# A change to a kernel

A Trainium2 kernel in Tile for eight cores. Each change is traced through the code before it is run; then its result is given, and at the end why.

## The inputs

From the reference program:

~~~python
D_MODEL = 1024
BATCH = 1
SEQ = 512
DEPTH = 2
MLA_HEADS = 8
MLA_NOPE = 64
MLA_ROPE = 32
MLA_V = 64
Q_LORA = 384
KV_LORA = 256
ROPE_BASE = 10000.0
DSA_HEADS = 8
DSA_DIM = 64
IDX_HEADS = 8
IDX_DIM = 32
TOPK_MAX = 256
D_MIX = MLA_HEADS * MLA_V + DSA_HEADS * DSA_DIM
N_EXPERTS = 16
N_GROUPS = 4
EXPERTS_PER_GROUP = N_EXPERTS // N_GROUPS
TOP_K_EXPERTS = 2
GROUP_SCORE_K = 2
D_FF_EXPERT = 512
ALPHA = (2.0 * DEPTH) ** 0.25
BETA = (8.0 * DEPTH) ** -0.25
Q_BLOCK = 128
LN_EPS = 1e-5
RMS_EPS = 1e-6
SPLIT_SIZES = (Q_LORA, KV_LORA, MLA_ROPE, DSA_HEADS * DSA_DIM, DSA_DIM, DSA_DIM,
               IDX_HEADS * IDX_DIM, IDX_DIM, IDX_HEADS)
SPLIT_POINTS = tuple(int(v) for v in np.cumsum(SPLIT_SIZES)[:-1])
IN_COLS = int(sum(SPLIT_SIZES))
DSA_V_START = int(sum(SPLIT_SIZES[:5]))
kernel_name = 'hybrid_mla_dsa_grouped_moe_deepnorm'
_drawn_inputs = setup_float32
def setup_float32(seed: int = 0) -> dict:
    key = jax.random.key(0)
    ks = jax.random.split(key, 20)
    f32 = jnp.float32
    nrm = lambda k, shape, s: jax.random.normal(k, shape, f32) * s
    col_scale = np.ones((IN_COLS,), np.float32)
    col_scale[DSA_V_START:DSA_V_START + DSA_DIM] = BETA
    w_in = nrm(ks[1], (DEPTH, D_MODEL, IN_COLS), D_MODEL ** -0.5) * jnp.asarray(col_scale)
    return {
        'x': jax.random.normal(ks[0], (BATCH, SEQ, D_MODEL), f32),
        'w_in': w_in,
        'q_norm_g': 1.0 + nrm(ks[2], (DEPTH, Q_LORA), 0.02),
        'w_q_up': nrm(ks[3], (DEPTH, Q_LORA, MLA_HEADS * (MLA_NOPE + MLA_ROPE)), Q_LORA ** -0.5),
        'kv_norm_g': 1.0 + nrm(ks[4], (DEPTH, KV_LORA), 0.02),
        'w_uk': nrm(ks[5], (DEPTH, KV_LORA, MLA_HEADS * MLA_NOPE), KV_LORA ** -0.5),
        'w_uv': nrm(ks[6], (DEPTH, KV_LORA, MLA_HEADS * MLA_V), BETA * KV_LORA ** -0.5),
        'w_o': nrm(ks[7], (DEPTH, D_MIX, D_MODEL), BETA * D_MIX ** -0.5),
        'ln1_g': 1.0 + nrm(ks[8], (DEPTH, D_MODEL), 0.02),
        'ln1_b': nrm(ks[9], (DEPTH, D_MODEL), 0.02),
        'router_w': nrm(ks[10], (D_MODEL, N_EXPERTS), D_MODEL ** -0.5),
        'router_bias': nrm(ks[11], (N_EXPERTS,), 0.01),
        'w_gate': nrm(ks[12], (DEPTH, N_EXPERTS, D_MODEL, D_FF_EXPERT), BETA * D_MODEL ** -0.5),
        'w_up': nrm(ks[13], (DEPTH, N_EXPERTS, D_MODEL, D_FF_EXPERT), BETA * D_MODEL ** -0.5),
        'w_down': nrm(ks[14], (DEPTH, N_EXPERTS, D_FF_EXPERT, D_MODEL), BETA * D_FF_EXPERT ** -0.5),
        'ln2_g': 1.0 + nrm(ks[15], (DEPTH, D_MODEL), 0.02),
        'ln2_b': nrm(ks[16], (DEPTH, D_MODEL), 0.02),
    }
def setup_float32(seed=0):
    import zlib
    import numpy as np
    out = dict(_drawn_inputs(seed))
    spreads = {}
    factors = {'q_norm_g': 8.0, 'kv_norm_g': 8.0, 'router_bias': 3.895}
    for name, (base, spread) in spreads.items():
        noise = np.random.default_rng([zlib.crc32(name.encode()), seed]).standard_normal(out[name].shape)
        drawn = base * np.exp(spread * noise) if base else spread * noise
        out[name] = __import__('jax').numpy.asarray(drawn.astype(out[name].dtype))
    for name, factor in factors.items():
        out[name] = (out[name] * factor).astype(out[name].dtype)
    return out
def setup_inputs():
    return {k: jnp.asarray(v).astype(jnp.bfloat16) for k, v in setup_float32(0).items()}
~~~

## The kernel

This version passes the check below. Parts that the changes do not touch are left out, as marked.

~~~python
import numpy as np
import ml_dtypes
import concourse.bass as bass
from concourse import mybir
BF = mybir.dt.bfloat16
F16 = mybir.dt.float16
F32 = mybir.dt.float32
AF = mybir.ActivationFunctionType
OP = mybir.AluOpType
AX = mybir.AxisListType
HAND = {mybir.EngineType.PE, mybir.EngineType.DVE, mybir.EngineType.Activation}
GROUPS = [list(range(8))]
DEPTH = 2
ALPHA = (2.0 * DEPTH) ** 0.25
NEG = -1.0e30
SLOTS = (0, 128, 256, 384)
CORES = ("core_a", "core_b", "hbm")
def input_shard_spec():
    return {
        "w_gate": (None, CORES, None, None),
        "w_up": (None, CORES, None, None),
        "w_down": (None, CORES, None, None),
    }
def _consts():
# ... lines 25 to 33 left out
    for r in range(8):
# ... lines 35 to 37 left out
        C = np.concatenate([c, c], 0)
        S = np.concatenate([-s, s], 0)
# ... lines 40 to 70 left out
    p2 = np.zeros((128, 256), np.float32)
# ... lines 72 to 75 left out
def kernel(tc, ins, outs):
# ... lines 77 to 79 left out
    cf_d = nc.inline_tensor(cf_np, name="c_f32")
    cb_d = nc.inline_tensor(cb_np, name="c_bf")
    cp_d = nc.inline_tensor(cp_np, name="c_pay")
    cg_d = nc.inline_tensor(cg_np, name="c_g")
    p2_d = nc.inline_tensor(p2_np, name="c_p2")
    pid = nc.sync.partition_id()
    ds = bass.ds
    V, A, G, PE = nc.vector, nc.scalar, nc.gpsimd, nc.tensor
    with tc.sbuf_pool(name="cst", bufs=1) as cst, tc.sbuf_pool(name="wts", bufs=1) as wp, \
# ... lines 89 to 92 left out
        def T(shape, dtype, name, pool=ap, bufs=1):
            tag = share.get(name, name)
            if tag not in full:
                return pool.tile(shape, dtype, name=name, tag=tag, bufs=bufs)
            fs, fd = full[tag]
            t = pool.tile(fs, fd, name=name, tag=tag, bufs=bufs)
            n = int(np.prod(shape[1:]))
            v = t[0:shape[0], :]
            if fd != dtype:
                v = v.bitcast(dtype)
            v = v[:, 0:n]
            if len(shape) == 3:
                v = v.rearrange("p (a b) -> p a b", a=shape[1])
            elif len(shape) == 4:
                v = v.rearrange("p (a b c) -> p a b c", a=shape[1], b=shape[2])
            return v
        turn = [0]
        def B(i):
            return pp.tile([128, 512], F32, name="bank%d" % i, tag="bank%d" % i, bufs=1)
        def P(name=None, dtype=F32, bufs=2):
            if name is None:
                turn[0] = (turn[0] + 1) % 5
                return B(turn[0])
            return pp.tile([128, 512 if dtype == F32 else 1024], dtype, name=name, tag=name, bufs=bufs)
        xb = T([128, 512], BF, "xb")
        xv = ins["x"][0].rearrange("(j r) f -> j (r f)", r=8)
        for hh in range(2):
            nc.sync.dma_start(out=xb[64 * hh:64 * hh + 64, :], in_=xv[:, ds(pid * 1024 + 512 * hh, 512)])
        cg = T([128, 2112], F16, "cg", cst)
        nc.scalar.dma_start(out=cg[:, 0:128], in_=cg_d[:, 0:128])
        cf = T([128, 384], F32, "cf", cst)
        nc.sync.dma_start(out=cf[:], in_=cf_d[ds(pid * 128, 128), :])
        cb = T([128, 128], BF, "cb", cst)
        nc.sync.dma_start(out=cb[64:128, :], in_=cb_d[ds(pid * 64, 64), :])
        pay = T([128, 64], F16, "pay", cst)
        payk = T([128, 320], F16, "payk", cst)
        nc.sync.dma_start(out=pay[:, 0:64], in_=cp_d[ds(pid * 128, 128), 0:64])
        V.memset(payk[:, 256:320], 0.0)
        p2 = T([128, 256], F32, "p2", cst)
        nc.sync.dma_start(out=p2[:], in_=p2_d[:, :])
        nc.scalar.dma_start(out=cg[:, 128:2112], in_=cg_d[:, 128:2112])
        ident = cg[:, 0:128]
        identb = T([128, 128], BF, "identb", cst)
        V.tensor_copy(identb[:], ident)
        onehot = cg[:, 128:640]
        triu = cg[:, 1152:1280]
        ones16 = cg[:, 1280:1408]
        iota1 = cg[:, 1408:1536]
        ident2 = cg[:, 1536:1600]
        pair = p2[:, 0:128]
        ones32 = p2[:, 128:256]
        eps = T([128, 2], F32, "eps", cst)
        V.memset(eps[:, 0:1], 1e-5)
        V.memset(eps[:, 1:2], 1e-6)
        vpay = T([64, 320], F16, "vpay", cst)
        V.memset(vpay[:], 1.0)
        dqT = T([128, 512], F16, "dqT", cst)
        V.tensor_copy(dqT[:], cg[:, 640:1152])
        W = {}
        WCH = ((1184, 1608), (384, 672), (0, 384), (672, 1184))
        def gate(dst, dep):
            if dep is not None:
                for _ in range(len(dst.shape) - 2):
                    dep = dep.unsqueeze(1)
                G.tensor_copy(dst, dep.broadcast_to(list(dst.shape)))
        def load_gq(l):
            gq = T([128, 5], BF, "gq", wp, 2)
            nc.sync.dma_start(out=gq[:, 0:3], in_=ins["q_norm_g"][l].rearrange("(k p) -> p k", p=128))
            nc.sync.dma_start(out=gq[:, 3:5], in_=ins["kv_norm_g"][l].rearrange("(k p) -> p k", p=128))
            W.setdefault(l, {})["gq"] = gq
        def load_ln(l, dep):
            lnp = T([128, 4, 512], BF, "lnp", wp, 2)
            gate(lnp[0:1, :, 0:1], dep)
            gate(lnp[64:65, :, 0:1], dep)
            for i, nm in enumerate(("ln1_g", "ln1_b", "ln2_g", "ln2_b")):
                for hh in range(2):
                    nc.sync.dma_start(out=lnp[64 * hh:64 * hh + 64, i, :],
                                      in_=ins[nm][l, 512 * hh:512 * hh + 512].partition_broadcast(64))
            W[l]["lnp"] = lnp
        def load_win(l, dep, chunks):
            w = W.setdefault(l, {})
            wi = ins["w_in"][l].rearrange("(k p) c -> p k c", p=128)
            if 0 in chunks:
                w["win"] = T([128, 8, 1608], BF, "win", wp)
            for ch in chunks:
                a, b = WCH[ch]
                gate(w["win"][0:1, 0:8:4, a:a + 1], dep)
                for k in range(0, 8, 4):
                    nc.sync.dma_start(out=w["win"][:, k:k + 4, a:b], in_=wi[:, k:k + 4, a:b])
        def load_mat(l, nm, key, shape, dep):
            t = T(shape, BF, nm, wp)
            gate(t[0:1, 0, 0:1], dep)
            nc.sync.dma_start(out=t[:], in_=ins[key][l].rearrange("(k p) c -> p k c", p=128))
            W[l][nm] = t
        def load_wo(l, dep):
            wo = T([128, 8, 1024], BF, "wo", wp)
            wov = ins["w_o"][l].rearrange("(k p) c -> p k c", p=128)
            gate(wo[0:1, 0:8:2, 0:1], dep)
            for k in range(4):
                nc.sync.dma_start(out=wo[:, 2 * k:2 * k + 2, :], in_=wov[:, 2 * k:2 * k + 2, :])
            W[l]["wo"] = wo
        def load_moe(l, dep):
            wg = T([128, 2, 8, 512], BF, "wg", wp)
            wu = T([128, 2, 8, 512], BF, "wu", wp)
            wd = T([128, 2, 4, 1024], BF, "wd", wp)
            gate(wg[0:1, :, 0:8:4, 0:1], dep)
            gate(wu[0:1, :, 0:8:4, 0:1], dep)
            gate(wd[0:1, :, 0:4:2, 0:1], dep)
            for e in range(2):
                for kk in range(2):
                    sl = slice(4 * kk, 4 * kk + 4)
                    nc.sync.dma_start(out=wg[:, e, sl, :], in_=ins["w_gate"][l, e].rearrange("(k p) c -> p k c", p=128)[:, sl, :])
                    nc.sync.dma_start(out=wu[:, e, sl, :], in_=ins["w_up"][l, e].rearrange("(k p) c -> p k c", p=128)[:, sl, :])
                for kk in range(2):
                    sl = slice(2 * kk, 2 * kk + 2)
                    nc.sync.dma_start(out=wd[:, e, sl, :], in_=ins["w_down"][l, e].rearrange("(k p) c -> p k c", p=128)[:, sl, :])
            W[l].update(wg=wg, wu=wu, wd=wd)
        rw = T([128, 8, 16], BF, "rw", cst)
        rb = T([64, 16], BF, "rb", cst)
        load_gq(0)
        load_win(0, None, (0, 2))
        def transpose4(src, dtype):
            ps = P("t", dtype, 2)
            for b in range(4):
                PE.transpose(ps[:, 128 * b:128 * b + 128], src[:, 128 * b:128 * b + 128],
                             identb[:] if dtype == BF else ident)
            xt = T([128, 4, 128], dtype, "xT%s" % ("b" if dtype == BF else "h"), bufs=2)
            V.tensor_copy(xt[:].rearrange("p b c -> p (b c)"), ps[:, 0:512])
            return xt
        def xk(xt, k):
            return xt[:, k % 4, 64 * (k // 4):64 * (k // 4) + 64]
        LNEXP = "natural_log_exp_and_others"
        A.preload_act_table_set(LNEXP)
        def rstd_from(ps_ap, n, name):
            r = T([128, 64], F32, name + "_r")
            A.activation(r[:], ps_ap, AF.Ln, bias=eps[:, 1:2], scale=1.0 / n)
            A.activation(r[:], r[:], AF.Exp, scale=-0.5)
            return r
        def add_resid(ps, resid, start, stop):
            for i in range(2):
                PE.matmul(ps, cg[:, 1856 + 128 * i:1984 + 128 * i], resid, start=(start and i == 0), stop=(stop and i == 1),
                          skip_group_check=True)
        def layernorm(z, w, which, odt=F16):
            st = T([128, 6], F32, "st")
# ... lines 237 to 253 left out
        def ahq(t_ap):
            return t_ap.rearrange("p (a h q) -> p h a q", a=4, h=8)
        def hj(t_ap, nh=8):
            return t_ap.rearrange("p (h a q) -> p h a q", h=nh, a=4)
        def keyview(KT, p0, p1, off, c0, c1):
            b = off // 64
            return KT[p0:p1, 4 * b + c0:4 * b + c1].rearrange("p c R q -> p (c R q)")
# ... lines 261 to 279 left out
        def attention(l, xt, resid):
# ... lines 281 to 283 left out
            G.tensor_copy(gq[:], w["gq"][:])
            pdk = B(0)
            for k in range(8):
                PE.matmul(pdk[0:64, 0:64], win[:, k, 1184:1248], xk(xt, k), start=(k == 0), stop=(k == 7))
            for k in range(8):
                PE.matmul(pdk[64:96, 0:64], win[:, k, 1568:1600], xk(xt, k), start=(k == 0), stop=(k == 7))
            A.activation(pay[0:96, 0:64], pdk[0:96, 0:64], AF.Copy)
            KD = T([128, 4, 8, 16], F16, "KD")
            with tc.collective(replica_groups=GROUPS, shared_outs=[KD[:]], sems=1) as cc:
                inc = cc.remote_dma_broadcast_einops(KD[:], pay[:].rearrange("p (x q) -> p x q", q=16), remote_sem=cc.sems[0],
                                                     repeat="R p x q -> S p x R q")
                cc.wait_inc(cc.sems[0], inc, acquire=[KD[:]])
            after_k(l, KD)
            pik = B(1)
            for k in range(8):
                PE.matmul(pik[0:64, 0:64], xk(xt, k), win[:, k, 1248:1312], start=(k == 0), stop=(k == 7))
            for k in range(8):
                PE.matmul(pik[0:64, 64:72], xk(xt, k), win[:, k, 1600:1608], start=(k == 0), stop=(k == 7))
            piq = B(2)
            for m in range(2):
                for k in range(8):
                    PE.matmul(piq[:, 64 * m:64 * m + 64], win[:, k, 1312 + 128 * m:1440 + 128 * m], xk(xt, k),
                              start=(k == 0), stop=(k == 7))
            iwc = T([128, 4], F32, "iwc")
            iwv = pik[0:64, 64:72].rearrange("p (g two) -> p two g", two=2)
            V.tensor_copy(iwc[0:64, :], iwv[:, 0, :])
            V.tensor_copy(iwc[64:128, :], iwv[:, 1, :])
            iqT = T([128, 8, 64], F16, "iqT")
            iqv = iqT[64:96].rearrange("p (m h) j -> p m h j", m=2)
            for h4 in range(4):
                src = piq[32 * h4:32 * h4 + 32, 0:128].rearrange("p (m j) -> p m j", m=2)
                if h4 >= 2:
                    A.activation(iqv[:, :, h4, :], src, AF.Copy)
                else:
                    V.tensor_copy(iqv[:, :, h4, :], src)
            A.activation(vpay[:, 256:320], pik[0:64, 0:64], AF.Copy)
            wsel = T([128, 4, 64], F16, "wsel")
            for g in range(4):
                G.tensor_scalar(wsel[:, g, :], ident2, iwc[:, g:g + 1], None, op0=OP.mult)
            rel = T([128, 4, 512], F16, "rel")
            for g in range(4):
                pd = B((3, 4, 5, 0)[g])
                PE.matmul(pd[:], iqT[64:96, 2 * g:2 * g + 2, :], keyview(KD, 64, 96, 0, 0, 4), start=True, stop=True)
                if g % 2:
                    A.activation(rel[:, g, :], pd[:], AF.Relu)
                else:
                    V.tensor_scalar(rel[:, g, :], pd[:], 0.0, None, op0=OP.max)
            pqa = B(1)
            for m in range(3):
                for k in range(8):
                    PE.matmul(pqa[:, 64 * m:64 * m + 64], win[:, k, 128 * m:128 * m + 128], xk(xt, k),
                              start=(k == 0), stop=(k == 7))
            sqq = T([128, 192], F32, "sqq")
            A.activation(sqq[:], pqa[:, 0:192], AF.Square)
            psc = B(2)
            for hf in range(2):
                for g in range(4):
                    PE.matmul(psc[64 * hf:64 * hf + 64, 0:256], wsel[:, g, :],
                              rel[:, g].rearrange("p (c R q) -> p c R q", c=4, R=8)[:, :, 4 * hf:4 * hf + 4, :],
                              start=(g == 0), stop=(g == 3))
            sc0 = T([128, 256], F32, "sc0")
            V.tensor_tensor(sc0[:], psc[:, 0:256], cf[:, 128:384], op=OP.add)
            lst = T([128, 129], F32, "lst")
            G.memset(lst[:, 0:1], 3.0e38)
            def rounds():
                cur = sc0
                for i in range(16):
                    V.max(lst[:, 1 + 8 * i:9 + 8 * i], cur[:])
                    if i < 15:
                        nxt = T([128, 256], F32, "scw%d" % (i % 2))
                        V.match_replace(nxt[:], lst[:, 1 + 8 * i:9 + 8 * i], cur[:], -3.0e38)
                        cur = nxt
                    yield
            rit = rounds()
            def adv(n):
                for _ in range(n):
                    next(rit, None)
            pss = P("t", F32, 2)
            for m2 in range(3):
                PE.matmul(pss[:, 0:64], ones32, sqq[:, 64 * m2:64 * m2 + 64], start=(m2 == 0), stop=(m2 == 2))
            rq = rstd_from(pss[:, 0:64], 384, "rq")
            krsw = T([128, 8, 32], BF, "krsw", wp)
            G.tensor_copy(krsw[:, :, 0:16], w["win"][:, :, 656:672])
            G.tensor_copy(krsw[:, :, 16:32], w["win"][:, :, 640:656])
            pkv = B(3)
            for t in range(2):
                for k in range(8):
                    PE.matmul(pkv[:, 64 * t:64 * t + 64], win[:, k, 384 + 128 * t:512 + 128 * t], xk(xt, k),
                              start=(k == 0), stop=(k == 7))
            sq = T([128, 128], F32, "sqk")
            A.activation(sq[:], pkv[:, 0:128], AF.Square)
            pkr = B(4)
            for k in range(8):
                PE.matmul(pkr[64:96, 0:64], win[:, k, 640:672], xk(xt, k), start=(k == 0), stop=(k == 7))
            for k in range(8):
                PE.matmul(pkr[96:128, 0:64], krsw[:, k, :], xk(xt, k), start=(k == 0), stop=(k == 7))
            pss2 = P("t", F32, 2)
            for t in range(2):
                PE.matmul(pss2[:, 0:64], ones32, sq[:, 64 * t:64 * t + 64], start=(t == 0), stop=(t == 1))
            kr = T([128, 64], F32, "kr")
            V.tensor_tensor(kr[64:128, :], pkr[64:128, 0:64], cf[64:128, 0:64], op=OP.mult)
            adv(1)
            q32 = T([128, 192], F32, "q32")
            for m in range(3):
                V.scalar_tensor_tensor(q32[:, 64 * m:64 * m + 64], pqa[:, 64 * m:64 * m + 64], gq[:, m:m + 1], rq[:],
                                       op0=OP.mult, op1=OP.mult)
            qn = T([128, 2, 192], F16, "qn")
            A.activation(qn[:, 0, :], q32[:], AF.Copy)
            rk = rstd_from(pss2[:, 0:64], 256, "rk")
            adv(1)
            V.tensor_tensor(qn[:, 1, :], q32[:], qn[:, 0, :], op=OP.subtract)
            adv(1)
            if l == 0:
                prep_weights(0)
            pqu = B(0)
            for h in range(8):
                for s in range(2):
                    for m in range(3):
                        PE.matmul(pqu[:, 64 * h:64 * h + 64], w["wq8"][:, m, h, :], qn[:, s, 64 * m:64 * m + 64],
                                  start=(s == 0 and m == 0), stop=(s == 1 and m == 2))
            for d in (64, 96):
                V.tensor_tensor(payk[d:d + 32, 256:320], kr[64:96, :], kr[96:128, :], op=OP.add)
            c32 = T([128, 128], F32, "c32")
            for t in range(2):
                V.scalar_tensor_tensor(c32[:, 64 * t:64 * t + 64], pkv[:, 64 * t:64 * t + 64], gq[:, 3 + t:4 + t], rk[:],
                                       op0=OP.mult, op1=OP.mult)
            A.activation(payk[:, 0:128], c32[:], AF.Copy)
            adv(1)
            V.tensor_tensor(payk[:, 128:256], c32[:], payk[:, 0:128], op=OP.subtract)
            KT = T([128, 20, 8, 16], F16, "KT")
            with tc.collective(replica_groups=GROUPS, shared_outs=[KT[:]], sems=1) as cc:
                inc = 0
                pv3 = payk[:].rearrange("p (x q) -> p x q", q=16)
                for xs in (slice(0, 10), slice(10, 20)):
                    inc += cc.remote_dma_broadcast_einops(KT[:, xs], pv3[:, xs], remote_sem=cc.sems[0],
                                                          repeat="R p x q -> S p x R q")
                cc.wait_inc(cc.sems[0], inc, acquire=[KT[:]])
            adv(2)
            qno = T([128, 512], F16, "qno")
            A.activation(qno[0:64, :], pqu[0:64, :], AF.Copy)
            V.tensor_tensor(qno[64:128, :], pqu[0:64, :], qno[0:64, :], op=OP.subtract)
            adv(1)
            ql = T([128, 2, 2, 512], F16, "ql")
            pql = [B(1), B(2)]
            for t in range(2):
                for h in range(8):
                    PE.matmul(pql[t][:].rearrange("p (a h q) -> p h a q", a=4, h=8)[:, h],
                              w["wukT"][:, h // 2, h % 2, 128 * t:128 * t + 128],
                              qno[:, 64 * h:64 * h + 64].rearrange("p (a q) -> p a q", a=4), start=True, stop=True)
            pt = P("t", F16, 2)
            for t in range(2):
                PE.transpose(pt[0:64, 128 * t:128 * t + 128], payk[:, 64 * t:64 * t + 64], ident)
            A.activation(vpay[:, 0:256], pt[0:64, 0:256], AF.Copy)
            VN = T([128, 4, 320], F16, "VN")
            with tc.collective(replica_groups=GROUPS, shared_outs=[VN[:]], sems=1) as cc:
                inc = cc.remote_dma_broadcast_einops(VN[:], vpay[:], remote_sem=cc.sems[0],
                                                     repeat="R (c q) f -> S (R q) c f", sizes={"q": 16})
                cc.wait_inc(cc.sems[0], inc, acquire=[VN[:]])
            after_kv(l, VN)
            qrT = T([128, 512], F16, "qrT")
            V.tensor_tensor(ahq(qrT[64:128, :]), hj(pqu[64:128, :]),
                            cf[64:128, 64:128].rearrange("p (a q) -> p a q", a=4).unsqueeze(1).broadcast_to([64, 8, 4, 16]),
                            op=OP.mult)
            for t in range(2):
                A.activation(ql[:, 0, t, :], pql[t][:], AF.Copy, scale=float(96.0 ** -0.5))
            for t in range(2):
                V.scalar_tensor_tensor(ql[:, 1, t, :], pql[t][:], float(96.0 ** -0.5), ql[:, 0, t, :], op0=OP.mult, op1=OP.subtract)
                adv(1)
            probs = T([128, 8, 512], F16, "probs")
            def softmax(name, lg):
                nm = T([128, 4], F32, name + "nm")
                den = T([128, 4], F32, name + "den")
                prob, dg, pt, pT = [None] * 4, [None] * 4, [None] * 4, [None] * 4
                def red(a):
                    n = 128 * (a + 1)
                    V.tensor_reduce(nm[:, a:a + 1], lg[a][:, 0:n], axis=AX.X, op=OP.max, negate=True)
                    prob[a] = probs[:, a + 4 * (name == "d"), :]
                    A.activation(prob[a][:, 0:n], lg[a][:, 0:n], AF.Exp, bias=nm[:, a:a + 1], accum_out=den[:, a:a + 1])
                def norm(a):
                    V.reciprocal(den[:, a:a + 1], den[:, a:a + 1])
                    dg[a] = T([128, 128], F16, "diag", bufs=4)
                    V.tensor_scalar(dg[a][:], ident, den[:, a:a + 1], None, op0=OP.mult)
                def flip(a):
                    pt[a] = P("t", F32, 2)
                    for c in range(a + 1):
                        PE.matmul(pt[a][:, 128 * c:128 * c + 128], prob[a][:, 128 * c:128 * c + 128], dg[a][:], start=True, stop=True)
                def move(a, on):
                    pT[a] = T([128, 4, 128], F16, "pT", bufs=4)
                    n = 128 * (a + 1)
                    v = pT[a][:, 0:a + 1].rearrange("p c x -> p (c x)")
                    for e, f, g in {"a": [(A, 0, n)], "v": [(V, 0, n)], "b": [(A, 0, n // 2), (V, n // 2, n)]}[on]:
                        if e is A:
                            A.activation(v[:, f:g], pt[a][:, f:g], AF.Copy)
                        else:
                            V.tensor_copy(v[:, f:g], pt[a][:, f:g])
                return red, norm, flip, move, pT
            def s_mla(a, ps):
                n = 128 * (a + 1)
                cols = slice(128 * a, 128 * a + 128)
                first = True
                for (ko, s) in ((0, 0), (128, 0), (0, 1)):
                    for t in range(2):
                        PE.matmul(ps[:, 0:n], ql[:, s, t, cols], keyview(KT, 0, 128, ko + 64 * t, 0, a + 1), start=first, stop=False)
                        first = False
                PE.matmul(ps[:, 0:n], qrT[64:128, cols], keyview(KT, 64, 128, 256, 0, a + 1), start=False, stop=False)
                PE.matmul(ps[:, 128 * a:n], onehot[64:128, cols], cb[64:128, :], start=False, stop=True)
            po = []
            def pv_mla(a):
                cols = slice(128 * a, 128 * a + 128)
                for t in range(2):
                    for c in range(a + 1):
                        PE.matmul(po[t][:, cols], VN[:, c, 128 * t:128 * t + 128], mT[a][:, c, :], start=(c == 0), stop=(c == a))
            def s_dsa(a):
                n = 128 * (a + 1)
                PE.matmul(dlg[a][:, 0:n], dqT[0:98, 128 * a:n], keyview(KD, 0, 98, 0, 0, a + 1), start=True, stop=False,
                          skip_group_check=True)
            def mask(a):
                n = 128 * (a + 1)
                PE.matmul(dlg[a][:, 0:n], onehot[0:64, 128 * a:n], mb[:, 0:n], start=False, stop=True, skip_group_check=True)
            def pv_dsa(a):
                for c in range(a + 1):
                    PE.matmul(pod[0:64, 128 * a:128 * a + 128], VN[:, c, 256:320], dT[a][:, c, :], start=(c == 0), stop=(c == a))
            mlg = [B(3), B(4)]
            dlg = []
# ... lines 508 to 510 left out
            s_mla(1, mlg[1])
            adv(1)
            mred(0)
            pdq = P("t", F32, 2)
            for m in range(4):
                for k in range(8):
                    PE.matmul(pdq[:, 64 * m:64 * m + 64], win[:, k, 672 + 128 * m:800 + 128 * m], xk(xt, k),
                              start=(k == 0), stop=(k == 7))
            adv(2)
            mred(1)
            mnorm(0)
            mlg.append(B(3))
            s_mla(2, mlg[2])
            for par in range(2):
                dst = ahq(dqT[0:64, :]).rearrange("p (m two) a q -> p two m a q", two=2)[:, par]
                A.activation(dst, hj(pdq[64 * par:64 * par + 64, 0:256], 4), AF.Copy, scale=0.125)
            adv(1)
            mnorm(1)
            mlg.append(B(4))
            s_mla(3, mlg[3])
# ... lines 531 to 537 left out
            s_dsa(1)
            adv(2)
            mred(2)
            pv_mla(0)
            pv_mla(1)
            adv(1)
            mnorm(2)
            dlg.append(B(3))
# ... lines 546 to 605 left out
            def wo_part(bs, last):
                for b in bs:
                    for hh in range(2):
                        PE.matmul(pmix[64 * hh:64 * hh + 64, :], mixT[:, b, :], w["wo"][:, b, 512 * hh:512 * hh + 512],
                                  start=False, stop=(b == last), skip_group_check=True)
# ... lines 611 to 622 left out
        def moe(l, x2):
# ... lines 624 to 626 left out
            with tc.collective(replica_groups=GROUPS, shared_outs=[xall[:]], sems=2) as cc:
                inc = 0
                for hh in range(2):
                    inc += cc.remote_dma_broadcast_einops(xall[:, :, 512 * hh:512 * hh + 512], x16[64 * hh:64 * hh + 64, :],
                                                          remote_sem=cc.sems[0], repeat="R (c q) f -> S (R q) c f",
                                                          sizes={"q": 16})
                cc.wait_inc(cc.sems[0], inc, acquire=[xall[:]])
            if l + 1 < DEPTH:
                dep = xall[0:1, 0, 0:1]
# ... lines 636 to 646 left out
            def R(shape, name):
                return T([64] + shape, F32, "r_" + name)
# ... lines 649 to 681 left out
            with tc.collective(replica_groups=GROUPS, shared_outs=[gall[:]], sems=1) as cc:
                inc = cc.remote_dma_broadcast_einops(gall[:], gate[:], remote_sem=cc.sems[0],
                                                     rearrange="R (c q) (S e) -> S (R q) c e", sizes={"q": 16, "e": 2})
                cc.wait_inc(cc.sems[0], inc, acquire=[gall[:]])
            sl = T([128, 4, 2], F16, "sl")
            ts(sl[:], gall[:], 0.0, None, op0=OP.is_gt)
# ... lines 688 to 699 left out
            def expert_pass(slot0, more):
# ... lines 701 to 705 left out
                S = T([128, 4, 2, 128], F16, "S")
# ... lines 707 to 766 left out
                for hh in range(2):
                    for c in range(4):
# ... lines 769 to 776 left out
                        else:
                            V.tensor_copy(dst, pq[:])
            expert_pass(SLOTS[0], False)
            most = nc.values_load(cnti[0:1, 0:1], min_val=0, max_val=512)
            with tc.If(most > 128):
                for slot0 in SLOTS[1:]:
                    expert_pass(slot0, True)
            recv = T([128, 8, 512], F16, "recv")
            with tc.collective(replica_groups=GROUPS, shared_outs=[recv[:]], sems=1) as cc:
                inc = 0
                for hh in range(2):
                    inc += cc.remote_dma_broadcast_einops(recv[64 * hh:64 * hh + 64], part[:, :, 512 * hh:512 * hh + 512],
                                                          remote_sem=cc.sems[0], rearrange="R (S q) c f -> S (c q) R f",
                                                          sizes={"q": 16})
                cc.wait_inc(cc.sems[0], inc, acquire=[recv[:]])
            if l + 1 < DEPTH:
                prep_weights(l + 1)
            pf = B(5)
            add_resid(pf[:], x2[:], True, False)
            for r in range(8):
                PE.matmul(pf[:], ident, recv[:, r, :], start=False, stop=(r == 7), skip_group_check=True)
            return layernorm(pf[:], w, 1, F16 if l + 1 < DEPTH else BF)
        def after_k(l, KD):
            if l == 0:
                dep = KD[0:1, 0, 0, 0:1]
                load_win(0, dep, (1,))
                load_mat(0, "wqn", "w_q_up", [128, 3, 768], dep)
                load_mat(0, "wuk", "w_uk", [128, 2, 512], dep)
        def after_kv(l, VN):
            dep = VN[0:1, 0, 0:1]
            if l == 0:
                load_win(0, dep, (3,))
                load_mat(0, "wuv", "w_uv", [128, 2, 512], dep)
                load_ln(0, dep)
                nc.sync.dma_start(out=rw[:], in_=ins["router_w"].rearrange("(k p) e -> p k e", p=128))
                nc.sync.dma_start(out=rb[:], in_=ins["router_bias"][:].partition_broadcast(64))
                load_wo(0, dep)
            load_moe(l, dep)
        with tc.manual_schedule(engines=HAND):
            xt = transpose4(xb, BF)
            resid = xb[:]
            for l in range(DEPTH):
                x2 = attention(l, xt, resid)
                x3 = moe(l, x2)
                if l + 1 < DEPTH:
                    xt = transpose4(x3, F16)
                    resid = x3[:]
        xo = x3
        fin = T([128, 2, 8, 512], BF, "wu", wp)
        fin = fin[0:64].rearrange("p e k f -> p (e k f)").rearrange("p (r f) -> p r f", r=8)
        with tc.collective(replica_groups=GROUPS, shared_outs=[fin[:]], sems=1) as cc:
            inc = 0
            for hh in range(2):
                inc += cc.remote_dma_broadcast_einops(fin[:, :, 512 * hh:512 * hh + 512], xo[64 * hh:64 * hh + 64, :],
                                                      remote_sem=cc.sems[0], repeat="R p f -> S p R f")
            cc.wait_inc(cc.sems[0], inc, acquire=[fin[:]])
        nc.sync.dma_start(out=out[0].rearrange("(j r) f -> j r f", r=8), in_=fin[:])
~~~

## The check

Each version is built for the chip and then run in the instruction-level simulator with its race detector on. The run must end, and the outputs must be finite and agree with the reference within bounds. A version can fail by a data race, a semaphore race, a deadlock, NaN or inf, wrong values, a read of memory that it has not written, or a refusal by the build. The simulator fills memory that was never written with NaN and refuses most reads of bytes that still belong to an earlier tile. Tile gives a tile its slot at its first write; tiles of one tag take their slots in the order in which the code first writes them, while other ready work may be reordered; a deadlock over slots is found when the kernel is built.

## Change 1, to the kernel above

~~~diff
--- before.py
+++ after.py
@@ -114,24 +114,26 @@
                 turn[0] = (turn[0] + 1) % 5
                 return B(turn[0])
             return pp.tile([128, 512 if dtype == F32 else 1024], dtype, name=name, tag=name, bufs=bufs)
+        W = {}
+        WCH = ((1184, 1608), (384, 672), (0, 384), (672, 1184))
+        cg = T([128, 2112], F16, "cg", cst)
+        ident = cg[:, 0:128]
+        nc.scalar.dma_start(out=ident, in_=cg_d[:, 0:128])
+        W[0] = {"win": T([128, 8, 1608], BF, "win", wp)}
+        for k in range(0, 8, 4):
+            nc.scalar.dma_start(out=W[0]["win"][:, k:k + 4, 1184:1608],
+                                in_=ins["w_in"][0].rearrange("(k p) c -> p k c", p=128)[:, k:k + 4, 1184:1608])
         xb = T([128, 512], BF, "xb")
         xv = ins["x"][0].rearrange("(j r) f -> j (r f)", r=8)
         for hh in range(2):
             nc.sync.dma_start(out=xb[64 * hh:64 * hh + 64, :], in_=xv[:, ds(pid * 1024 + 512 * hh, 512)])
-        cg = T([128, 2112], F16, "cg", cst)
-        nc.scalar.dma_start(out=cg[:, 0:128], in_=cg_d[:, 0:128])
-        cf = T([128, 384], F32, "cf", cst)
-        nc.sync.dma_start(out=cf[:], in_=cf_d[ds(pid * 128, 128), :])
-        cb = T([128, 128], BF, "cb", cst)
-        nc.sync.dma_start(out=cb[64:128, :], in_=cb_d[ds(pid * 64, 64), :])
         pay = T([128, 64], F16, "pay", cst)
         payk = T([128, 320], F16, "payk", cst)
         nc.sync.dma_start(out=pay[:, 0:64], in_=cp_d[ds(pid * 128, 128), 0:64])
+        cf = T([128, 384], F32, "cf", cst)
+        cb = T([128, 128], BF, "cb", cst)
+        p2 = T([128, 256], F32, "p2", cst)
         V.memset(payk[:, 256:320], 0.0)
-        p2 = T([128, 256], F32, "p2", cst)
-        nc.sync.dma_start(out=p2[:], in_=p2_d[:, :])
-        nc.scalar.dma_start(out=cg[:, 128:2112], in_=cg_d[:, 128:2112])
-        ident = cg[:, 0:128]
         identb = T([128, 128], BF, "identb", cst)
         V.tensor_copy(identb[:], ident)
         onehot = cg[:, 128:640]
@@ -147,9 +149,6 @@
         vpay = T([64, 320], F16, "vpay", cst)
         V.memset(vpay[:], 1.0)
         dqT = T([128, 512], F16, "dqT", cst)
-        V.tensor_copy(dqT[:], cg[:, 640:1152])
-        W = {}
-        WCH = ((1184, 1608), (384, 672), (0, 384), (672, 1184))
         def gate(dst, dep):
             if dep is not None:
                 for _ in range(len(dst.shape) - 2):
@@ -172,7 +171,7 @@
         def load_win(l, dep, chunks):
             w = W.setdefault(l, {})
             wi = ins["w_in"][l].rearrange("(k p) c -> p k c", p=128)
-            if 0 in chunks:
+            if "win" not in w:
                 w["win"] = T([128, 8, 1608], BF, "win", wp)
             for ch in chunks:
                 a, b = WCH[ch]
@@ -210,7 +209,10 @@
         rw = T([128, 8, 16], BF, "rw", cst)
         rb = T([64, 16], BF, "rb", cst)
         load_gq(0)
-        load_win(0, None, (0, 2))
+        load_win(0, None, (1,))
+        nc.sync.dma_start(out=cg[:, 1536:1600], in_=cg_d[:, 1536:1600])
+        nc.sync.dma_start(out=p2[:], in_=p2_d[:, :])
+        nc.sync.dma_start(out=cf[:], in_=cf_d[ds(pid * 128, 128), :])
         def transpose4(src, dtype):
             ps = P("t", dtype, 2)
             for b in range(4):
@@ -308,41 +310,63 @@
             iwv = pik[0:64, 64:72].rearrange("p (g two) -> p two g", two=2)
             V.tensor_copy(iwc[0:64, :], iwv[:, 0, :])
             V.tensor_copy(iwc[64:128, :], iwv[:, 1, :])
-            iqT = T([128, 8, 64], F16, "iqT")
-            iqv = iqT[64:96].rearrange("p (m h) j -> p m h j", m=2)
+            wsel = T([128, 4, 64], F16, "wsel")
+            for g in range(4):
+                V.tensor_scalar(wsel[:, g, :], ident2, iwc[:, g:g + 1], None, op0=OP.mult)
+            iqT = [T([128, 2, 2, 64], F16, "iqT%d" % i) for i in range(2)]
             for h4 in range(4):
                 src = piq[32 * h4:32 * h4 + 32, 0:128].rearrange("p (m j) -> p m j", m=2)
+                dst = iqT[h4 // 2][64:96, :, h4 % 2, :]
                 if h4 >= 2:
-                    A.activation(iqv[:, :, h4, :], src, AF.Copy)
+                    A.activation(dst, src, AF.Copy)
                 else:
-                    V.tensor_copy(iqv[:, :, h4, :], src)
+                    V.tensor_copy(dst, src)
             A.activation(vpay[:, 256:320], pik[0:64, 0:64], AF.Copy)
-            wsel = T([128, 4, 64], F16, "wsel")
-            for g in range(4):
-                G.tensor_scalar(wsel[:, g, :], ident2, iwc[:, g:g + 1], None, op0=OP.mult)
+            krsw = T([128, 8, 32], BF, "krsw", wp)
+            G.tensor_copy(krsw[:, :, 0:16], w["win"][:, :, 656:672])
+            G.tensor_copy(krsw[:, :, 16:32], w["win"][:, :, 640:656])
+            pkv = B(3)
+            for t in range(2):
+                for k in range(8):
+                    PE.matmul(pkv[:, 64 * t:64 * t + 64], win[:, k, 384 + 128 * t:512 + 128 * t], xk(xt, k),
+                              start=(k == 0), stop=(k == 7))
+            sq = T([128, 128], F32, "sqk")
+            A.activation(sq[:], pkv[:, 0:128], AF.Square)
             rel = T([128, 4, 512], F16, "rel")
             for g in range(4):
-                pd = B((3, 4, 5, 0)[g])
-                PE.matmul(pd[:], iqT[64:96, 2 * g:2 * g + 2, :], keyview(KD, 64, 96, 0, 0, 4), start=True, stop=True)
+                pd = B((4, 5, 0, 1)[g])
+                PE.matmul(pd[:], iqT[g % 2][64:96, g // 2], keyview(KD, 64, 96, 0, 0, 4), start=True, stop=True)
                 if g % 2:
                     A.activation(rel[:, g, :], pd[:], AF.Relu)
                 else:
                     V.tensor_scalar(rel[:, g, :], pd[:], 0.0, None, op0=OP.max)
-            pqa = B(1)
-            for m in range(3):
-                for k in range(8):
-                    PE.matmul(pqa[:, 64 * m:64 * m + 64], win[:, k, 128 * m:128 * m + 128], xk(xt, k),
-                              start=(k == 0), stop=(k == 7))
-            sqq = T([128, 192], F32, "sqq")
-            A.activation(sqq[:], pqa[:, 0:192], AF.Square)
+            pss2 = P("t", F32, 2)
+            for t in range(2):
+                PE.matmul(pss2[:, 0:64], ones32, sq[:, 64 * t:64 * t + 64], start=(t == 0), stop=(t == 1))
+            rk = rstd_from(pss2[:, 0:64], 256, "rk")
+            pkr = P("t", F32, 2)
+            for k in range(8):
+                PE.matmul(pkr[64:96, 0:64], win[:, k, 640:672], xk(xt, k), start=(k == 0), stop=(k == 7))
+            for k in range(8):
+                PE.matmul(pkr[96:128, 0:64], krsw[:, k, :], xk(xt, k), start=(k == 0), stop=(k == 7))
             psc = B(2)
             for hf in range(2):
                 for g in range(4):
                     PE.matmul(psc[64 * hf:64 * hf + 64, 0:256], wsel[:, g, :],
                               rel[:, g].rearrange("p (c R q) -> p c R q", c=4, R=8)[:, :, 4 * hf:4 * hf + 4, :],
                               start=(g == 0), stop=(g == 3))
+            c32 = T([128, 128], F32, "c32")
+            for t in range(2):
+                V.scalar_tensor_tensor(c32[:, 64 * t:64 * t + 64], pkv[:, 64 * t:64 * t + 64], gq[:, 3 + t:4 + t], rk[:],
+                                       op0=OP.mult, op1=OP.mult)
+            A.activation(payk[:, 0:128], c32[:], AF.Copy)
+            kr = T([128, 64], F32, "kr")
+            V.tensor_tensor(kr[64:128, :], pkr[64:128, 0:64], cf[64:128, 0:64], op=OP.mult)
+            for d in (64, 96):
+                V.tensor_tensor(payk[d:d + 32, 256:320], kr[64:96, :], kr[96:128, :], op=OP.add)
             sc0 = T([128, 256], F32, "sc0")
             V.tensor_tensor(sc0[:], psc[:, 0:256], cf[:, 128:384], op=OP.add)
+            V.tensor_tensor(payk[:, 128:256], c32[:], payk[:, 0:128], op=OP.subtract)
             lst = T([128, 129], F32, "lst")
             G.memset(lst[:, 0:1], 3.0e38)
             def rounds():
@@ -358,38 +382,41 @@
             def adv(n):
                 for _ in range(n):
                     next(rit, None)
+            KT = T([128, 20, 8, 16], F16, "KT")
+            with tc.collective(replica_groups=GROUPS, shared_outs=[KT[:]], sems=1) as cc:
+                inc = 0
+                pv3 = payk[:].rearrange("p (x q) -> p x q", q=16)
+                for xs in (slice(0, 10), slice(10, 20)):
+                    inc += cc.remote_dma_broadcast_einops(KT[:, xs], pv3[:, xs], remote_sem=cc.sems[0],
+                                                          repeat="R p x q -> S p x R q")
+                cc.wait_inc(cc.sems[0], inc, acquire=[KT[:]])
+            pqa = B(4)
+            for m in range(3):
+                for k in range(8):
+                    PE.matmul(pqa[:, 64 * m:64 * m + 64], win[:, k, 128 * m:128 * m + 128], xk(xt, k),
+                              start=(k == 0), stop=(k == 7))
+            sqq = T([128, 192], F32, "sqq")
+            A.activation(sqq[:], pqa[:, 0:192], AF.Square)
+            pt = P("t", F16, 2)
+            for t in range(2):
+                PE.transpose(pt[0:64, 128 * t:128 * t + 128], payk[:, 64 * t:64 * t + 64], ident)
             pss = P("t", F32, 2)
             for m2 in range(3):
                 PE.matmul(pss[:, 0:64], ones32, sqq[:, 64 * m2:64 * m2 + 64], start=(m2 == 0), stop=(m2 == 2))
+            A.activation(vpay[:, 0:256], pt[0:64, 0:256], AF.Copy)
             rq = rstd_from(pss[:, 0:64], 384, "rq")
-            krsw = T([128, 8, 32], BF, "krsw", wp)
-            G.tensor_copy(krsw[:, :, 0:16], w["win"][:, :, 656:672])
-            G.tensor_copy(krsw[:, :, 16:32], w["win"][:, :, 640:656])
-            pkv = B(3)
-            for t in range(2):
-                for k in range(8):
-                    PE.matmul(pkv[:, 64 * t:64 * t + 64], win[:, k, 384 + 128 * t:512 + 128 * t], xk(xt, k),
-                              start=(k == 0), stop=(k == 7))
-            sq = T([128, 128], F32, "sqk")
-            A.activation(sq[:], pkv[:, 0:128], AF.Square)
-            pkr = B(4)
-            for k in range(8):
-                PE.matmul(pkr[64:96, 0:64], win[:, k, 640:672], xk(xt, k), start=(k == 0), stop=(k == 7))
-            for k in range(8):
-                PE.matmul(pkr[96:128, 0:64], krsw[:, k, :], xk(xt, k), start=(k == 0), stop=(k == 7))
-            pss2 = P("t", F32, 2)
-            for t in range(2):
-                PE.matmul(pss2[:, 0:64], ones32, sq[:, 64 * t:64 * t + 64], start=(t == 0), stop=(t == 1))
-            kr = T([128, 64], F32, "kr")
-            V.tensor_tensor(kr[64:128, :], pkr[64:128, 0:64], cf[64:128, 0:64], op=OP.mult)
-            adv(1)
+            VN = T([128, 4, 320], F16, "VN")
+            with tc.collective(replica_groups=GROUPS, shared_outs=[VN[:]], sems=1) as cc:
+                inc = cc.remote_dma_broadcast_einops(VN[:], vpay[:], remote_sem=cc.sems[0],
+                                                     repeat="R (c q) f -> S (R q) c f", sizes={"q": 16})
+                cc.wait_inc(cc.sems[0], inc, acquire=[VN[:]])
+            adv(2)
             q32 = T([128, 192], F32, "q32")
             for m in range(3):
                 V.scalar_tensor_tensor(q32[:, 64 * m:64 * m + 64], pqa[:, 64 * m:64 * m + 64], gq[:, m:m + 1], rq[:],
                                        op0=OP.mult, op1=OP.mult)
             qn = T([128, 2, 192], F16, "qn")
             A.activation(qn[:, 0, :], q32[:], AF.Copy)
-            rk = rstd_from(pss2[:, 0:64], 256, "rk")
             adv(1)
             V.tensor_tensor(qn[:, 1, :], q32[:], qn[:, 0, :], op=OP.subtract)
             adv(1)
@@ -401,45 +428,20 @@
                     for m in range(3):
                         PE.matmul(pqu[:, 64 * h:64 * h + 64], w["wq8"][:, m, h, :], qn[:, s, 64 * m:64 * m + 64],
                                   start=(s == 0 and m == 0), stop=(s == 1 and m == 2))
-            for d in (64, 96):
-                V.tensor_tensor(payk[d:d + 32, 256:320], kr[64:96, :], kr[96:128, :], op=OP.add)
-            c32 = T([128, 128], F32, "c32")
-            for t in range(2):
-                V.scalar_tensor_tensor(c32[:, 64 * t:64 * t + 64], pkv[:, 64 * t:64 * t + 64], gq[:, 3 + t:4 + t], rk[:],
-                                       op0=OP.mult, op1=OP.mult)
-            A.activation(payk[:, 0:128], c32[:], AF.Copy)
-            adv(1)
-            V.tensor_tensor(payk[:, 128:256], c32[:], payk[:, 0:128], op=OP.subtract)
-            KT = T([128, 20, 8, 16], F16, "KT")
-            with tc.collective(replica_groups=GROUPS, shared_outs=[KT[:]], sems=1) as cc:
-                inc = 0
-                pv3 = payk[:].rearrange("p (x q) -> p x q", q=16)
-                for xs in (slice(0, 10), slice(10, 20)):
-                    inc += cc.remote_dma_broadcast_einops(KT[:, xs], pv3[:, xs], remote_sem=cc.sems[0],
-                                                          repeat="R p x q -> S p x R q")
-                cc.wait_inc(cc.sems[0], inc, acquire=[KT[:]])
+            after_kv(l, VN)
             adv(2)
             qno = T([128, 512], F16, "qno")
             A.activation(qno[0:64, :], pqu[0:64, :], AF.Copy)
+            adv(1)
             V.tensor_tensor(qno[64:128, :], pqu[0:64, :], qno[0:64, :], op=OP.subtract)
             adv(1)
             ql = T([128, 2, 2, 512], F16, "ql")
-            pql = [B(1), B(2)]
+            pql = [B(1), B(5)]
             for t in range(2):
                 for h in range(8):
                     PE.matmul(pql[t][:].rearrange("p (a h q) -> p h a q", a=4, h=8)[:, h],
                               w["wukT"][:, h // 2, h % 2, 128 * t:128 * t + 128],
                               qno[:, 64 * h:64 * h + 64].rearrange("p (a q) -> p a q", a=4), start=True, stop=True)
-            pt = P("t", F16, 2)
-            for t in range(2):
-                PE.transpose(pt[0:64, 128 * t:128 * t + 128], payk[:, 64 * t:64 * t + 64], ident)
-            A.activation(vpay[:, 0:256], pt[0:64, 0:256], AF.Copy)
-            VN = T([128, 4, 320], F16, "VN")
-            with tc.collective(replica_groups=GROUPS, shared_outs=[VN[:]], sems=1) as cc:
-                inc = cc.remote_dma_broadcast_einops(VN[:], vpay[:], remote_sem=cc.sems[0],
-                                                     repeat="R (c q) f -> S (R q) c f", sizes={"q": 16})
-                cc.wait_inc(cc.sems[0], inc, acquire=[VN[:]])
-            after_kv(l, VN)
             qrT = T([128, 512], F16, "qrT")
             V.tensor_tensor(ahq(qrT[64:128, :]), hj(pqu[64:128, :]),
                             cf[64:128, 64:128].rearrange("p (a q) -> p a q", a=4).unsqueeze(1).broadcast_to([64, 8, 4, 16]),
@@ -521,6 +523,8 @@
             mnorm(0)
             mlg.append(B(3))
             s_mla(2, mlg[2])
+            if l == 0:
+                A.activation(dqT[64:98, :], cg[64:98, 640:1152], AF.Copy)
             for par in range(2):
                 dst = ahq(dqT[0:64, :]).rearrange("p (m two) a q -> p two m a q", two=2)[:, par]
                 A.activation(dst, hj(pdq[64 * par:64 * par + 64, 0:256], 4), AF.Copy, scale=0.125)
@@ -799,13 +803,19 @@
         def after_k(l, KD):
             if l == 0:
                 dep = KD[0:1, 0, 0, 0:1]
-                load_win(0, dep, (1,))
+                load_win(0, dep, (2,))
                 load_mat(0, "wqn", "w_q_up", [128, 3, 768], dep)
                 load_mat(0, "wuk", "w_uk", [128, 2, 512], dep)
         def after_kv(l, VN):
             dep = VN[0:1, 0, 0:1]
             if l == 0:
+                gate(cg[0:1, 128:129], dep)
+                gate(cg[0:1, 1600:1601], dep)
+                nc.sync.dma_start(out=cg[:, 128:1536], in_=cg_d[:, 128:1536])
+                gate(cb[64:65, 0:1], dep)
+                nc.sync.dma_start(out=cb[64:128, :], in_=cb_d[ds(pid * 64, 64), :])
                 load_win(0, dep, (3,))
+                nc.sync.dma_start(out=cg[:, 1600:2112], in_=cg_d[:, 1600:2112])
                 load_mat(0, "wuv", "w_uv", [128, 2, 512], dep)
                 load_ln(0, dep)
                 nc.sync.dma_start(out=rw[:], in_=ins["router_w"].rearrange("(k p) e -> p k e", p=128))
~~~

### Trace

1. The hunks, in diff order.
 - Prologue: `W`, `WCH`, `cg`, `ident` and the first `win` tile move up. ACT's queue loads `cg[:, 0:128]` and win columns 1184:1608. Loads of `cf`, `cb`, `p2` and `cg[:, 128:2112]` leave this place.
 - The full `dqT` fill goes away.
 - `load_win` allocates on `"win" not in w`.
 - Early loads: win chunk 1, `cg[:, 1536:1600]`, `p2`, `cf`.
 - Indexer: `wsel` moves from G to V; `iqT` becomes two tiles; `krsw`, `pkv` (bank 3), `sq`, `pss2`, `rk`, `pkr` (now tag "t"), `c32`, `kr` and the payk writes move up; `pd` uses banks 4, 5, 0, 1.
 - The KT collective, `pqa` (bank 4), `pt`, `pss` and the VN collective come before `q32`; `adv` calls move.
 - `after_kv` follows `pqu`; `pql` uses banks 1 and 5.
 - `dqT[64:98]` is filled by ACT at l == 0.
 - `after_k` loads chunk 2; `after_kv` loads the rest of `cg`, and `cb`.

2. Win chunks: is each column loaded before its reader?
 - Layer 0, chunk 0 (1184:1608): two ACT DMAs, k 0..3 and 4..7. Readers are `pdk`, `pik` and `piq`.
 - Chunk 1 (384:672): `load_win(0, None, (1,))`. `W[0]` already has "win", so the same tile is used. Readers are `krsw` (640:672), `pkv` (384:640) and `pkr` (640:672).
 - Chunk 2 (0:384): loaded in `after_k`, which the code calls before `pqa`. Chunk 3 (672:1184) is loaded in `after_kv`, before `pdq`.
 - `load_gq(0)` uses `setdefault`, so the new `W[0]` survives. For layer 1, `W.setdefault(1, {})` lacks "win", so the first call allocates. Every column has its writer first.

3. `cg` arrives in four pieces: 0:128, 1536:1600, 128:1536 and 1600:2112. They cover 2112 columns without a gap.
 - Before `after_kv`, the printed readers are `ident`, `identb` and `ident2` (1536:1600), all in early pieces.
 - `onehot` is read by `s_mla`, after `after_kv`. `add_resid` reads 1856:2112 later; `iota1`, `triu` and `ones16` have no printed earlier reader.
 - The gates write one element, `cg[0:1, 128:129]` and `cg[0:1, 1600:1601]`, each inside the DMA that then overwrites it. `dep` is [1, 1] and dst has two dims, so no unsqueeze runs. Tile orders write after write.
 - `prep_weights(0)` runs before `after_kv` and its body is left out; whether it reads 1600:1856 cannot be seen.

4. `cf`, `cb`, `p2`: `cf` and `p2` are loaded before `attention` is traced, so `ones32` in `pss2` and `cf` in `kr` and `sc0` have writers. `cb[64:128]` is gated and loaded in `after_kv`; its printed reader is the last matmul of `s_mla`. The gate writes partition 64, inside the loaded range.

5. `dqT`: are any read bytes now unwritten? `s_dsa` reads `dqT[0:98, 128 * a:n]`. Rows 0:64 come from the two `ahq(dqT[0:64, :])` writes, par 0 and 1. Rows 64:98 come from `A.activation(dqT[64:98, :], cg[64:98, 640:1152], AF.Copy)`, all 512 columns. Rows 98:128 are no longer written, but the printed read stops at 98. The source lies in 128:1536, loaded by then. Layer 1 rewrites rows 0:64 only, so rows 64:98 persist. `s_dsa(0)` is unprinted; to have been right before, it had to follow the writes of rows 0:64, and the new fill precedes those.

6. `iqT`: do the heads still pair up? Old head index was 4m + h4, and group g read 2g and 2g+1.
 - g = 0: m 0, h4 0 and 1. New: `iqT[0][64:96, 0]`, holding h4 0 and 1.
 - g = 1: `iqT[1][.., 0]`, h4 2 and 3.
 - g = 3: `iqT[1][.., 1]`, m 1, h4 2 and 3.
 The pairs agree. Two tiles of 512 B replace one of 1024 B; whether "iqT" had a shared tag is in the omitted lines.

7. `wsel` on V: fp16 SBUF in, fp16 out, an fp32 [128, 1] scalar. The Trainium skill's VectorE page warns that a DVE read after a DVE write needs a semaphore; `iwc` is written just before. Tile generates those waits, so the neighbour is covered.

8. PSUM banks, by PE order.
 - pd0 takes bank 4. pd1 takes 5. pd2 takes bank 0 after the `pay` copy. pd3 takes bank 1 after the `iwc` and `vpay` copies.
 - `psc` takes bank 2 after the four iqT copies.
 - `pqa` takes bank 4 after rel 0. `pqu` takes bank 0 after rel 2.
 - `pql` takes banks 1 and 5 after rel 3 and rel 1.
 - `mlg` banks 3 and 4 need `c32` and `sq`, then `q32` and `sqq`, all earlier in the code. Every release precedes its next writer.

9. Tag "t" has two slots. Order: `pss2`, `pkr`, `pt`, `pss`. `pt` needs `pss2` read by `rk`'s Ln; `pss` needs `pkr` read by `kr`.
 Could the hand order cycle? ACT: sq, rel 1, rel 3, rk, payk copy. V: rel 0, rel 2, c32, kr, payk adds, sc0, payk subtract. PE: pkv, pd, pss2, pkr, psc, pqa, pt. `c32` waits on `rk`, which waits on `pss2`, which waits on `sq`. `pt` waits on the payk copy, after `c32`. No arrow points back.
 `prep_weights(0)` now begins with `pkv` already consumed in program order, where it formerly was still to be read by `c32`.

10. payk: 0:128 by ACT, 128:256 by V after it, 256:320 rows 64:128 by the adds, rows 0:64 by the memset. All precede the KT broadcast. `vpay[:, 256:320]` and `vpay[:, 0:256]` both precede the VN broadcast.
 The adds read `kr` from two quadrants. The VectorE page warns of a hang and of a back-end refusal for differing starts. The instructions themselves are unchanged; their new follower `sc0` has one SBUF input, and the payk subtract behind it has two. Tile adds the wait for the hang case.

11. `adv`: before the common tail the old count was 9. New: 2 + 1 + 1 + 2 + 1 + 1 + 2 = 10. The generator has 16 rounds, and `next(rit, None)` tolerates extras. The tail advances at least as far as before.

12. Collectives keep the order KD, KT, VN, one semaphore each. `after_kv` still comes after `prep_weights(0)`, so weight tags are rewritten no earlier relative to its reads.

13. Forecast: no fault follows from the printed lines. The riskiest new access is the read of late `cg` columns, `dqT[64:98]` included; for the printed readers of 128:1536 it is closed by `nc.sync.dma_start(out=cg[:, 128:1536], ...)` in `after_kv` before `s_mla`. Left over are the unseen `prep_weights` reads and the share table. A pass is expected.

Verdict before the run: it passes the check (chance of passing: 77 in 100).

### Result

The version passed the check.

## Why change 1 passed

A near version read memory that it had not written, or went out of bounds:

~~~text
concourse.bass_interp.WorkerFailure: Worker process crashed during simulation: 1 (exit code 1), 2 (exit code 1), 3 (exit code 1), 4 (exit code 1), 5 (exit code 1), 6 (exit code 1), 7 (exit code 1), 8 (exit code 1)
Worker 1 raised RuntimeError: Attempt to read data for sbuf tensor dqT_130 (id: 17) accessed memory that's partially uninitialized
(The other workers' errors are in this exception's `raised`, and on stderr.)
~~~

From that version to this one:

~~~diff
--- before.py
+++ after.py
@@ -524,4 +524,6 @@
             mlg.append(B(3))
             s_mla(2, mlg[2])
+            if l == 0:
+                A.activation(dqT[64:98, :], cg[64:98, 640:1152], AF.Copy)
             for par in range(2):
                 dst = ahq(dqT[0:64, :]).rearrange("p (m two) a q -> p two m a q", two=2)[:, par]
@@ -811,5 +813,4 @@
                 gate(cg[0:1, 1600:1601], dep)
                 nc.sync.dma_start(out=cg[:, 128:1536], in_=cg_d[:, 128:1536])
-                V.tensor_copy(dqT[96:98, :], cg[96:98, 640:1152])
                 gate(cb[64:65, 0:1], dep)
                 nc.sync.dma_start(out=cb[64:128, :], in_=cb_d[ds(pid * 64, 64), :])
~~~

The riskiest place is `dqT`. The change deletes `V.tensor_copy(dqT[:], cg[:, 640:1152])`, which had given all 128 rows a value in the starting kernel. The printed reader `s_dsa` takes `dqT[0:98, 128 * a:n]`. The two `ahq(dqT[0:64, :])` writes cover rows 0:64, so rows 64:98 need another writer.

`A.activation(dqT[64:98, :], cg[64:98, 640:1152], AF.Copy)` supplies them: 34 rows, all 512 columns. Its source is loaded in `after_kv` by the DMA of `cg[:, 128:1536]`, earlier in the code, and Tile orders the copy behind it. Running at `l == 0` alone is enough: the printed layer 1 code rewrites only rows 0:64 of this persistent tile.

The near version instead had `V.tensor_copy(dqT[96:98, :], cg[96:98, 640:1152])`. That wrote two rows and left rows 64:96 without a writer. The message names `dqT_130` as "partially uninitialized", which fits those 32 rows. It does not name the reading instruction; likely it is a matmul of `s_dsa`. The two hunks replace the two-row fill with the 34-row one, and the run passes.

The deciding rule, that every byte a matmul reads must have been written, comes from the stated check and the message; the row ranges come from the code.

The trace in hindsight. The forecast was right. Step 5 decided it: it set the read of `dqT[0:98]` against the writers of rows 0:64 and 64:98 and found no gap. The recounts hold: `adv` 9 before and 10 now, the bank order 4, 5, 0, 1, and the four pieces of `cg` covering 2112 columns.

Step 3 left `prep_weights` reads of 1600:1856 open, step 5 inferred the place of the unprinted `s_dsa(0)`, and step 6 left the share table open. The pass closes these for the simulator; it settles nothing about the chip. Step 13 named `dqT[64:98]` within the riskiest access, and the near version failed on that tile.

To carry over. When a whole-tile fill is replaced by partial writes, list the row range of each remaining writer and check that together they cover every row of the widest read, here `dqT[0:98]`.
